# Two feed-forward layers around an attention and state-space mixer with adaptive norms

A Trainium2 kernel in Tile, and a series of changes to it. Each change is traced through the code, then its result is given.

Weights stream through the `raw` ring on the sync DMA queue, and `split_hi` on ScalarE and `split_lo` on VectorE turn each quantum into a high and a low part, which `mm3` multiplies in three matmuls. The first FFN, the mixer projections, attention, the state-space scan, the gates, the output products and the second FFN follow one another, while `pe_fill` and the generator `ssm_prep` slip the modulation vectors and the scan's matrices between them. The eight PSUM banks are tags with one slot each, and many SBUF tags such as `ssm_G0` are handed from one owner to the next. Tile orders conflicting accesses: a new tile of a tag takes its slot at its first write, once every accessor of the old tile is finished. In the gate loop, `events` places the attention and scan work behind numbered gate products.

## The inputs

The reference program's inputs, by name, type and shape:

~~~text
x: float32 [1, 256, 1024]
c: float32 [1, 1024]
w_ada: float32 [1, 1024, 9216]
b_ada: float32 [1, 9216]
norm_ffn1: float32 [1, 1024]
w_ffn1_in: float32 [1, 1024, 5632]
w_ffn1_out: float32 [1, 2816, 1024]
norm_mix: float32 [1, 1024]
w_in: float32 [1, 1024, 4096]
lam_re: float32 [1, 32, 64]
lam_im: float32 [1, 32, 64]
log_dt: float32 [1, 32]
ssm_b_re: float32 [1, 32, 64, 16]
ssm_b_im: float32 [1, 32, 64, 16]
ssm_c_re: float32 [1, 32, 16, 64]
ssm_c_im: float32 [1, 32, 16, 64]
ssm_d: float32 [1, 512]
w_glu: float32 [1, 512, 512]
b_glu: float32 [1, 512]
w_br_att: float32 [1, 512, 1024]
w_br_ssm: float32 [1, 512, 1024]
w_out: float32 [1, 1024, 1024]
norm_ffn2: float32 [1, 1024]
w_ffn2_in: float32 [1, 1024, 5632]
w_ffn2_out: float32 [1, 2816, 1024]
norm_final: float32 [1024]
~~~

## The kernel

This version passes the check below. Parts that the changes do not touch are left out, as marked.

~~~python
import math
from collections import deque
from contextlib import ExitStack
import concourse.bass as bass
import concourse.tile as tile
from concourse import mybir
from concourse._compat import with_exitstack
from concourse.masks import make_identity
F32 = mybir.dt.float32
F32R = mybir.dt.float32r
I32 = mybir.dt.int32
AF = mybir.ActivationFunctionType
ALU = mybir.AluOpType
S = 256
D = 1024
FF = 2816
KD = D // 128
NPAIR = FF // 256
HEADS = 8
SCALE = 0.125
EPS = 1e-6
MAGIC = 12582912.0
NC4 = S // 4
NRAW = 4
LATE = 6
NSPLIT = 5
AHEAD = 4
FILL_DELAY = 4
PUMP = 1
MIX_ADA = (0, 0, 1, 1, 1, 1, 1, 1, 1, 1, 1, 1, 1, 1)
HOLD = 3
RAWS = 2
KTILES = 7
WARM = (10, 0, 2, 2, 4)
HOOKS = ((3, 6, 7, 9), (6, 9, 10, 11))
ORDERED = 2
E_ = mybir.EngineType
MAN = None
STREAMED = ("h_hi", "h_lo", "big0", "big1", "ssm_L", "ssm_Pr", "ssm_Pi")
FILL = (
    ("ones", "cols0", "ada0", "ada1", "ada2", "ada3", "ada4"),
    ("ident", "cols", "ada5", "ada6", "ada7", "ada8", "dq", "ldt"),
# ... lines 43 to 46 left out
PADW = 32
WN = 128
@with_exitstack
def kernel_body(ctx, tc, T, out):
    nc = tc.nc
    parts = {}
    def part(name):
        parts[name] = ctx.enter_context(tc.tile_pool(name=name, bufs=1))
        return parts[name]
    part("const")
    place = {}
    for i in range(5):
        for t in (STREAMED if i == 0 else ()) + (f"a{i}",):
            place[t] = f"str{i}"
        for t in FILL[i] if i < 4 else ():
            place[t] = f"fill{i}"
    part("str0").tile([128, PAD0 // 4], F32, name="pad0")
# ... lines 64 to 68 left out
    part("wts").tile([128, PADW // 4], F32, name="padw")
    place.update(w_hi="wts", w_lo="wts")
    pool = part("pool")
    class Const:
        def tile(self, shape, dt, name):
            return parts[place.get(name, "const")].tile(shape, dt, name=name)
    const = Const()
    psum = ctx.enter_context(tc.tile_pool(name="psum", bufs=1, space=bass.MemoryType.PSUM))
    def bank(i):
        return psum.tile([128, 512], F32, tag=f"bank{i}", name=f"bank{i}")
    def sb(tag, shape, dt=F32, bufs=1, name=None):
        return parts[place.get(tag, "pool")].tile(shape, dt, tag=tag, name=name or tag, bufs=bufs)
    x, w_ada, w_in = T["x"], T["w_ada"][0], T["w_in"][0]
    NFF = FF // 128
    raw_items = []
    quanta = []
    def add_unit(view, srcs, halves):
        raw_items.append(("w", view, srcs))
        for f in halves:
            quanta.append((len(raw_items) - 1, f))
    def in_unit(w, c0):
        add_unit(
            [KD, 256], [(slice(None), w[:, c0:c0 + 256].rearrange("(k p) c -> p k c", p=128))],
            [lambda r: r[:, :, 0:128], lambda r: r[:, :, 128:256]],
        )
    def two_unit(w, c0, c1):
        add_unit(
            [KD, 256],
            [(slice(128 * i, 128 * i + 128), w[:, c:c + 128].rearrange("(k p) c -> p k c", p=128))
             for i, c in enumerate((c0, c1))],
            [lambda r: r[:, :, 0:128], lambda r: r[:, :, 128:256]],
        )
    def row_unit(w, k0):
        add_unit(
            [2, D], [(slice(None), w[k0 * 128:(k0 + 2) * 128, :].rearrange("(k p) c -> p k c", p=128))],
            [lambda r: r[:, 0:1, :], lambda r: r[:, 1:2, :]],
        )
    def ada_unit(v, j):
        raw_items.append(("a", [2, D], [(
            slice(None),
            w_ada[j * 256:(j + 1) * 256, v * D:(v + 1) * D].rearrange("(k p) c -> p k c", p=128),
        )], v, j))
    def ada_block(b):
        raw_items.append(("b", [KD, 256], [
            (slice(128 * n, 128 * n + 128),
             w_ada[:, v * D + b * 128:v * D + (b + 1) * 128].rearrange("(k p) c -> p k c", p=128))
            for n, v in enumerate((1, 0))
        ]))
    def ffn_plan(first):
        if first:
            pairs = [(first,)] + [(j, j + 1) for j in range(first + 1, NFF, 2)]
            outs = [2, 2, 4] + [2] * (len(pairs) - 3)
        else:
            pairs = [(j, j + 1) for j in range(0, NFF, 2)]
            outs = [0] + [2] * (len(pairs) - 1)
        plan, o = [], 0
        for p, n in zip(pairs, outs):
            plan.append(("in", p))
            for _ in range(min(n, NFF - HOLD - o)):
                plan.append(("out", o))
                o += 1
        while o < NFF - HOLD:
            plan.append(("out", o))
            o += 1
        return plan
    def ffn_units(w_gu, w_down, first, spread):
        spread = deque(spread)
        units = []
        if first:
            fc = first * 128
            for kb in range(KD):
                ada_block(kb)
                src = w_gu[kb * 128:(kb + 1) * 128, :].rearrange("p (g f) -> p g f", g=2)[:, :, 0:fc]
                add_unit([2, fc], [(slice(None), src)], [lambda r: r[:, 0:1, :], lambda r: r[:, 1:2, :]])
        for kind, a in ffn_plan(first) + [("out", o) for o in range(NFF - HOLD, NFF)]:
            if kind == "in":
                if len(a) == 2:
                    units.append(lambda a=a: in_unit(w_gu, a[0] * 128))
                    units.append(lambda a=a: in_unit(w_gu, FF + a[0] * 128))
                else:
                    units.append(lambda a=a: two_unit(w_gu, a[0] * 128, FF + a[0] * 128))
            elif a % 2 == 0:
                units.append(lambda a=a: row_unit(w_down, a))
        total, put, room = len(spread), 0, len(units) - 5
        for n, u in enumerate(units):
            u()
            while put < total and put * room < total * (n + 1):
                ada_unit(*spread.popleft())
                put += 1
    ffn_units(T["w_ffn1_in"][0], T["w_ffn1_out"][0], KTILES, [(v, j) for v in (2, 4, 3) for j in range(4)])
    mix_ada = deque((v, j) for v in (5, 7, 6) for j in range(4))
    def mix_sprinkle(n=1):
        for _ in range(n):
            if mix_ada:
                ada_unit(*mix_ada.popleft())
    def quarter_units(w, n):
        for j in range(n):
            add_unit(
                [4, 512], [(slice(None), w[:, j * 512:(j + 1) * 512].rearrange("(k p) c -> p k c", p=128))],
                [lambda r: r[:, :, 0:256], lambda r: r[:, :, 256:512]],
            )
    def v_units():
        for j in range(2):
            add_unit(
                [4, 512], [(slice(None), w_in[j * 512:(j + 1) * 512, 1024:1536].rearrange("(k p) c -> p k c", p=128))],
                [lambda r: r[:, 0:2, :], lambda r: r[:, 2:4, :]],
            )
    for n, c0 in enumerate((0, 256, 512, 768, 1536, 1792)):
        if n == 4:
            v_units()
        in_unit(w_in, c0)
        mix_sprinkle(MIX_ADA[n])
    for j in range(8):
        in_unit(w_in, 2048 + 256 * j)
        mix_sprinkle(MIX_ADA[6 + j])
    quarter_units(T["w_glu"][0], 1)
    quarter_units(T["w_br_att"][0], 2)
    quarter_units(T["w_br_ssm"][0], 2)
    for j in range(4):
        row_unit(T["w_out"][0], 2 * j)
    assert not mix_ada
    ffn_units(T["w_ffn2_in"][0], T["w_ffn2_out"][0], 0, [(8, j) for j in range(4)])
    state = {"loaded": 0, "split": 0, "q": 0, "bank": 3}
    done = set()
    raw_tiles = {}
    split_tiles = {}
    acc = {}
    pe_fill = deque()
    def load():
        while state["loaded"] < len(raw_items) and (state["loaded"] < NRAW or state["loaded"] - NRAW in done):
            i = state["loaded"]
            a, b = raw_items[i][1]
            r = sb("raw", [128, 2048], bufs=NRAW)[:, 0:a * b].rearrange("p (a b) -> p a b", a=a)
            for cs, src in raw_items[i][2]:
                nc.sync.dma_start(out=r[:, :, cs], in_=src)
            raw_tiles[i] = r
            state["loaded"] += 1
    def consume_ada(i):
        v, j = raw_items[i][3:]
        r = raw_tiles.pop(i)
        if j == 0:
            acc[v] = sb("acc", [128, D], bufs=2)
        a = acc[v]
        for k in range(2):
            cs = csil[:, 2 * j + k, 0:1]
            if j == 0 and k == 0:
                nc.vector.tensor_scalar(a, r[:, k, :], cs, None, op0=ALU.mult)
            else:
                nc.vector.scalar_tensor_tensor(out=a, in0=r[:, k, :], scalar=cs, in1=a, op0=ALU.mult, op1=ALU.add)
        if j == 3:
            ada_done(v)
    def finish(i):
        done.add(i)
        load()
    def run_ada(i):
        while i < len(raw_items) and raw_items[i][0] == "a" and i not in done:
            consume_ada(i)
            finish(i)
            i += 1
    def split_hi(k):
        i, view = quanta[k]
        r = view(raw_tiles[i])
        a, b = r.shape[1:]
        hi = sb("w_hi", [128, 1024], F32R, bufs=NSPLIT)[:, 0:a * b].rearrange("p (a b) -> p a b", a=a)
        nc.scalar.copy(hi, r)
        state["split"] += 1
        return k, r, hi
    def split_lo(k, r, hi):
        i = quanta[k][0]
        a, b = r.shape[1:]
        lo = sb("w_lo", [128, 1024], F32R, bufs=NSPLIT)[:, 0:a * b].rearrange("p (a b) -> p a b", a=a)
        nc.vector.tensor_tensor(out=lo, in0=r, in1=hi.bitcast(F32), op=ALU.subtract)
        split_tiles[k] = (hi, lo)
        if k + 1 == len(quanta) or quanta[k + 1][0] != i:
            raw_tiles.pop(i)
            finish(i)
            run_ada(i + 1)
    def ensure_split(q):
        while state["split"] <= min(q, len(quanta) - 1) and quanta[state["split"]][0] in raw_tiles:
            split_lo(*split_hi(state["split"]))
    def fill(force=False):
        if pe_fill and (force or pe_fill[0][0] <= state["q"]):
            pe_fill.popleft()[1]()
    def nextq(ahead=AHEAD):
        q = state["q"]
        state["q"] += 1
        ensure_split(q + ahead)
        assert q in split_tiles
        return split_tiles.pop(q)
    def mm3(o, st, mv, first, last):
        nc.tensor.matmul(o, st[0], mv[0], start=first, stop=False)
        nc.tensor.matmul(o, st[0], mv[1], start=False, stop=False)
        nc.tensor.matmul(o, st[1], mv[0], start=False, stop=last)
    rows = [const.tile([n, 128], F32, name=f"rows{i}") for i, n in enumerate((8, 80, 56))]
# ... lines 263 to 269 left out
    def small_loads():
        r0 = 0
        for nm in ("lam_re", "lam_im"):
            nc.gpsimd.dma_start(out=rows[2][r0:r0 + 16, :], in_=T[nm][0].rearrange("(i g) p -> i (g p)", g=2))
            r0 += 16
        for nm, n in (("norm_mix", 8), ("norm_ffn2", 8), ("ssm_d", 4), ("b_glu", 4)):
            nc.gpsimd.dma_start(out=rows[2][r0:r0 + n, :], in_=T[nm].rearrange("o (k p) -> (o k) p", p=128))
            r0 += n
        nc.gpsimd.dma_start(out=ldt2, in_=T["log_dt"].rearrange("o (i g) -> (o g) i", g=2))
    ones = const.tile([128, 128], F32, name="ones")
    nc.vector.memset(ones, 1.0)
    one1 = ones[:, 0:1]
    mhalf = const.tile([128, 2], F32, name="mhalf")
    nc.vector.memset(mhalf, -0.5)
    ident = const.tile([128, 128], F32, name="ident")
    make_identity(nc, ident)
    csil = const.tile([128, KD, 32], F32, name="csil")
    nc.gpsimd.memset(csil, 0.0)
    xT = const.tile([128, KD, S], F32, name="xT")
    ldt2 = const.tile([2, 16], F32, name="ldt2")
    sel = const.tile([2, 2, 64], F32, name="sel")
    cols0 = const.tile([128, 80], F32, name="cols0")
    cols = const.tile([128, 56], F32, name="cols")
    bada = cols0[:, 0:72].rearrange("p (v k) -> p v k", k=KD)
    ldt = const.tile([128, 16], F32, name="ldt")
    norm_cols = {1: cols0[:, 72:80], 4: cols[:, 32:40], 7: cols[:, 40:48]}
    hbglu = const.tile([128, 4], F32, name="hbglu")
    dq = const.tile([128, 16], F32, name="dq")
    lam_r, lam_i = cols[:, 0:16], cols[:, 16:32]
    def small_inputs():
        p = bank(7)
        nc.tensor.transpose(p[:, 0:56], rows[2], ident[0:56, 0:56])
        nc.tensor.matmul(p[:, 64:80], sel.rearrange("k a b -> k (a b)"), ldt2, start=True, stop=True)
        nc.vector.tensor_copy(cols, p[:, 0:56])
        nc.vector.tensor_copy(ldt, p[:, 64:80])
        nc.vector.tensor_scalar(hbglu, cols[:, 52:56], 0.5, None, op0=ALU.mult)
        dv = dq.rearrange("p (j n) -> p j n", n=4)
        for n in range(4):
            nc.scalar.copy(dv[96:128, :, n], cols[32 * n:32 * n + 32, 48:52])
    ada = {v: const.tile([128, KD], F32, name=f"ada{v}") for v in range(9)}
    def ada_cols(v, p, ks):
        o, b, g = ada[v][:, ks], bada[:, v, ks], norm_cols[v][:, ks] if v in norm_cols else None
        if len(p.shape) == 3:
            o, b, g = (z if z is None else z.rearrange("p (q n) -> p q n", n=2) for z in (o, b, g))
        if v in norm_cols:
            nc.vector.scalar_tensor_tensor(out=o, in0=p, scalar=1.0, in1=b, op0=ALU.add, op1=ALU.add)
            nc.vector.tensor_tensor(out=o, in0=o, in1=g, op=ALU.mult)
        else:
            nc.vector.tensor_tensor(out=o, in0=p, in1=b, op=ALU.add)
            if v % 3 == 2:
                nc.vector.tensor_scalar(o, o, 0.5, None, op0=ALU.mult)
    def spacer():
        p = bank(state["bank"])
        nc.tensor.transpose(p[:, 0:8], rows[0], ident[0:8, 0:8])
    def ada_done(v):
        a = acc.pop(v)
        def sums():
            p = bank(state["bank"])
            for q in range(4):
                nc.tensor.matmul(
                    p[32 * q:32 * q + 32, 0:256], ones[:, 0:32], a[:, q * 256:(q + 1) * 256], start=True, stop=True,
                    tile_position=(0, 32 * q),
                )
            rs = sb("ada_rows", [128, 256])
            nc.scalar.copy(rs, p[:, 0:256])
            pe_fill.appendleft((state["q"] + 1, lambda: turn_rows(rs)))
        def turn_rows(rs):
            p = bank(state["bank"])
            for n in range(2):
                nc.tensor.transpose(p[:, n * 128:n * 128 + 128], rs[:, n * 128:(n + 1) * 128], ident)
            ada_cols(v, p[:, 0:256].rearrange("p (n q c) -> p q n c", n=2, q=4)[:, :, :, 0], slice(0, KD))
            pe_fill.appendleft((state["q"] + 1, spacer))
        pe_fill.append((state["q"] + FILL_DELAY, sums))
    block_sb = {}
    def ada_block_mm(b):
        i = 2 * b
        r = raw_tiles.pop(i)
        p = bank(7)
        for k in range(KD):
            q = 32 * (k % 4)
            nc.tensor.matmul(
                p[q:q + 32, 0:256], csil[:, k, :], r[:, k, :], start=(k < 4), stop=(k >= 4), tile_position=(0, q)
            )
        finish(i)
        a = sb("acc", [128, 256], bufs=2)
        nc.scalar.copy(a, p[:, 0:256])
        block_sb[b] = a
    def ada_block_cols(b):
        a = block_sb.pop(b)
        p = bank(7)
        for n in range(2):
            nc.tensor.matmul(p[:, n:n + 1], a[:, n * 128:(n + 1) * 128], one1, start=True, stop=True)
        ks = slice(b, b + 1)
        ada_cols(1, p[:, 0:1], ks)
        ada_cols(0, p[:, 1:2], ks)
    def rstd_of(sums):
        r = sb("rstd", [128, 4], bufs=2)
        nc.vector.tensor_scalar(r[:, 0:2], sums, 1.0 / D, EPS, op0=ALU.mult, op1=ALU.add)
        nc.gpsimd.tensor_tensor(out=r[:, 2:4], in0=r[:, 0:2], in1=mhalf, op=ALU.pow)
        return r[:, 2:4]
    def rstd_rows(r, p):
        dg = sb("diag", [128, S])
        nc.vector.tensor_tensor(
            out=dg.rearrange("p (t c) -> p t c", t=2), in0=ident.unsqueeze(1).to_broadcast([128, 2, 128]),
            in1=r.unsqueeze(2).to_broadcast([128, 2, 128]), op=ALU.mult,
        )
        nc.tensor.matmul(p[:, 0:S], ones, dg, start=True, stop=True)
        return p[:, 0:S]
    def new_h():
        return sb("h_hi", [128, KD, S], F32R), sb("h_lo", [128, KD, S], F32R)
    def make_h(h, l, rb, ks):
        A, B = ada[3 * l + 1], ada[3 * l]
        pend = []
        def low():
            k, t = pend.pop(0)
            nc.vector.scalar_tensor_tensor(
                out=h[1][:, k, :], in0=t, scalar=B[:, k:k + 1], in1=h[0][:, k, :].bitcast(F32),
                op0=ALU.add, op1=ALU.subtract,
            )
        for k in ks:
            t = sb("h_t", [128, S], bufs=3)
            nc.vector.scalar_tensor_tensor(
                out=t, in0=xT[:, k, :], scalar=A[:, k:k + 1], in1=rb, op0=ALU.mult, op1=ALU.mult
# ... lines 393 to 399 left out
    def hk(h, k):
        return h[0][:, k, :], h[1][:, k, :]
    def tile_b(o, w, h, nk, c0=0):
        hi, lo = w
        for k in range(nk):
            mm3(o, (hi[:, k, c0:c0 + 128], lo[:, k, c0:c0 + 128]), hk(h, k), k == 0, k == nk - 1)
    def out_banks():
        bs = [bank(4 + j) for j in range(4)]
        return [bs[j // 2][:, (j % 2) * S:(j % 2) * S + S] for j in range(KD)]
    def proj_mm(ob, w, a, j, first, last):
        mm3_o = ob[j]
        wj = (w[0][:, 0, j * 128:(j + 1) * 128], w[1][:, 0, j * 128:(j + 1) * 128])
        nc.tensor.matmul(mm3_o, wj[0], a[0], start=first and j % 2 == 0, stop=False)
        nc.tensor.matmul(mm3_o, wj[0], a[1], start=False, stop=False)
        nc.tensor.matmul(mm3_o, wj[1], a[0], start=False, stop=last and j % 2 == 1)
    def tail_group(g, ob, ws, acts, gate):
        js = (2 * g, 2 * g + 1)
        for n in range(HOLD):
            for j in js:
                proj_mm(ob, ws[n], acts[n], j, False, n == HOLD - 1)
        def add():
            for j in js:
                nc.vector.scalar_tensor_tensor(
                    out=xT[:, j, :], in0=ob[j], scalar=gate[:, j:j + 1], in1=xT[:, j, :], op0=ALU.mult, op1=ALU.add
                )
        return add
    def add_to(o, a):
        nc.vector.tensor_tensor(out=o, in0=o, in1=a, op=ALU.add)
    def square(g, sq):
        nc.scalar.activation(sq, xT[:, 2 * g:2 * g + 2, :], AF.Square)
    def token_sums(p, parts, first=True, last=True):
        for n, z in enumerate(parts):
            for t in range(2):
                nc.tensor.matmul(
                    p[:, t:t + 1], z[:, t * 128:(t + 1) * 128], one1, start=(first and n == 0 and t == 0),
                    stop=(last and n == len(parts) - 1 and t == 1),
                )
        return p[:, 0:2]
    def proj_tail(ob, ws, acts, gate, each):
        sq = sb("h_lo", [128, KD // 2, 2, S])
        for g in range(KD // 2):
            tail_group(g, ob, ws, acts, gate)()
            each(g)
            square(g, sq[:, g])
            if g == 2:
                add_to(sq[:, 0], sq[:, 1])
                add_to(sq[:, 0], sq[:, 2])
        add_to(sq[:, 0], sq[:, 3])
        return lambda: [sq[:, 0, n, :] for n in range(2)]
# ... lines 449 to 473 left out
    XW = S + 2
    def raw_rows(l, first_tag):
        A, B = ada[3 * l + 1], ada[3 * l]
# ... lines 477 to 484 left out
        def each(g):
            for n in range(2):
                j = 2 * g + n
                hi, lo = xg[g][:, n, 0, 0:S], xg[g][:, n, 1, 0:S]
                nc.scalar.activation(hi, xT[:, j, :], AF.Copy, scale=A[:, j:j + 1])
                stt(lo, xT[:, j, :], A[:, j:j + 1], hi.bitcast(F32), ALU.mult, ALU.subtract)
        return xg, each
    def raw_pair(xg, bs, ahead=AHEAD, mid=None, late=None):
        w = [nextq(ahead)]
        if mid:
            mid()
        w.append(nextq(ahead))
        for k in range(KD):
            if late and k == LATE:
                late()
            for (hi, lo), b in zip(w, bs):
                x_hi, x_lo = xg[k // 2][:, k % 2, 0], xg[k // 2][:, k % 2, 1]
                mm3(b[:, 0:XW], (hi[:, k, :], lo[:, k, :]), (x_hi, x_lo), k == 0, k == KD - 1)
    turn = ExitStack()
    def act_tile(g):
        return sb(f"a{g % 5}", [128, 2, 2, S], F32R)
    def ffn_evac(dst, pg, pu, f):
        hi, lo = dst[:, :, 0, :], dst[:, :, 1, :]
        nc.scalar.activation(f, pg, AF.Silu)
        nc.vector.tensor_tensor(out=f, in0=f, in1=pu, op=ALU.mult)
        nc.scalar.copy(hi, f)
        nc.vector.tensor_tensor(out=lo, in0=f, in1=hi.bitcast(F32), op=ALU.subtract)
    def evac_tile(g):
        return sb(("silu", "act_f")[g % 2], [128, 2, S])
    def ffn(h, gate, first, step, each, prepare=None, raw=None, final=False):
        acts = {}
        ng = 0 if first else 4
# ... lines 517 to 590 left out
    def small(name, shape=P16):
        return const.tile(list(shape), F32, name=name)
    scr_n = iter(range(1000))
    def tt(o, a, b, op):
        nc.vector.tensor_tensor(out=o, in0=a, in1=b, op=op)
    def stt(o, a, s, b, op0, op1):
        nc.vector.scalar_tensor_tensor(out=o, in0=a, scalar=s, in1=b, op0=op0, op1=op1)
    def ts1(o, a, s0, op0, s1=None, op1=None):
        if op1 is None:
            nc.vector.tensor_scalar(o, a, s0, None, op0=op0)
        else:
            nc.vector.tensor_scalar(o, a, s0, s1, op0=op0, op1=op1)
    def scratch(n):
        return [const.tile(P16, F32, name=f"scr{next(scr_n)}") for _ in range(n)]
# ... lines 605 to 627 left out
    PI_A = 3.140625
    PI_B = 0.0009670257568359375
    PI_C = 6.277114152908325e-07
# ... lines 631 to 662 left out
    def together(*gens):
        gens = list(gens)
        while gens:
            for g in list(gens):
                if next(g, gens) is gens:
                    gens.remove(g)
                else:
                    yield
    def cmul(o_r, o_i, a_r, a_i, b_r, b_i, tmp):
        tt(o_r, a_r, b_r, ALU.mult)
        tt(tmp, a_i, b_i, ALU.mult)
        yield
        tt(o_i, a_r, b_i, ALU.mult)
        tt(o_r, o_r, tmp, ALU.subtract)
        yield
        tt(tmp, a_i, b_r, ALU.mult)
        tt(o_i, o_i, tmp, ALU.add)
        yield
    def csq(o_r, o_i, a_r, a_i):
        t, = scratch(1)
        tt(t, a_i, a_i, ALU.mult)
        stt(o_i, a_r, 2.0, a_i, ALU.mult, ALU.mult)
        tt(o_r, a_r, a_r, ALU.mult)
        tt(o_r, o_r, t, ALU.subtract)
# ... lines 687 to 691 left out
    def ssm_loads():
        for i, nm in enumerate(("ssm_b_re", "ssm_b_im")):
            nc.sync.dma_start(out=b_raw[i], in_=T[nm][0].rearrange("(i g) p c -> (g p) i c", g=2))
        for i, nm in enumerate(("ssm_c_re", "ssm_c_im")):
            nc.sync.dma_start(out=c_raw[i][:, :, 0, :], in_=T[nm][0].rearrange("(j g) c p -> (g c) j p", g=8))
            nc.gpsimd.tensor_copy(c_raw[i][:, :, 1, :], c_raw[i][:, :, 0, :])
    def bc(a, n):
        return a.unsqueeze(2).to_broadcast([128, 16, n])
    Gp = [sb(f"big{i}", [128, 16, 4, 2, 16]) for i in range(2)]
    def ssm_prep():
# ... lines 702 to 733 left out
        R = sb("ssm_R", [128, 16, NC4])
        yield
        yield
        nc.scalar.copy(R, bc(mag, NC4))
        nc.gpsimd.memset(R[:, :, 0:1], 0.0)
        ssm["R"] = R
        yield
        pw = pcs
        def place(dst, tau, srcs):
            for d, s in zip(dst, srcs):
                for g in range(2):
                    nc.scalar.copy(d[64 * g:64 * g + 64, :, tau, g, :], s[64 * g:64 * g + 64])
# ... lines 746 to 749 left out
            yield from cmul(nxt[0], nxt[1], cur[0], cur[1], bc(a_r, 16), bc(a_i, 16), ptmp)
            place(Gp, 4 - n, cur)
            cur = nxt
            yield
        yield
        place(Gp, 0, cur)
        prep_ok[0] = False
        yield
        yield
        yield
        Cc = pcs[1]
        for i in range(2):
            p = bank(3)
            for j in range(4):
                nc.tensor.transpose(
                    p[:, j * 128:(j + 1) * 128], c_raw[i][:, j].rearrange("p a b -> p (a b)"), ident
                )
            pv = p.rearrange("p (i g c) -> p i g c", g=2, c=16)
            for g in range(2):
                rs = slice(64 * g, 64 * g + 64)
                for d in (Cc[i][rs], Cm[i][rs, :, g, :]):
                    nc.scalar.activation(d, pv[rs, :, g, :], AF.Copy, scale=-1.0 if i else 1.0)
            yield
        G = [sb(f"ssm_G{i}", [128, 16, 128]) for i in range(2)]
        for i in range(2):
            for q in range(4):
                p = bank(2 + q % 2)
                for n in range(4):
                    nc.tensor.transpose(
                        p[:, n * 128:(n + 1) * 128],
                        Gp[i][:, 4 * q + n].rearrange("p t g c -> p (t g c)"), ident,
                    )
                nc.scalar.copy(
                    G[i][:, 4 * q:4 * q + 4, :].rearrange("p a b -> p (a b)"), p
                )
                yield
        ssm["G"] = G
        p = bank(3)
        for j in range(4):
            for n in range(2):
                for q in range(4):
                    nc.tensor.matmul(
                        p[32 * q:32 * q + 32, j * 128:(j + 1) * 128],
                        Cm[n][:, 4 * j + q].rearrange("p g c -> p (g c)"),
                        Gp[n][:, 4 * j + q].rearrange("p t g c -> p (t g c)"),
                        start=(n == 0), stop=(n == 1), tile_position=(0, 32 * q),
                    )
        kt = b_buf.rearrange("p a b c -> p (a b c)")[:, 0:512]
        nc.scalar.copy(kt, p)
        yield
# ... lines 800 to 804 left out
        L = ssm_L
        pq = p.rearrange("p (i c) -> p i c", c=32)
        k0 = sb("ssm_U", [128, 16, 32])
        hi = slice(96, 128)
        tt(k0[hi], ident[hi, 96:128].unsqueeze(1).to_broadcast([32, 16, 32]),
           dq[hi].unsqueeze(2).to_broadcast([32, 16, 32]), ALU.mult)
        tt(k0[hi], k0[hi], pq[hi], ALU.add)
        for t0 in range(4):
            rs = slice(32 * t0, 32 * t0 + 32)
            for t1 in range(t0, 4):
                s = 3 - (t1 - t0)
                src = k0[hi] if s == 3 else pq[32 * s:32 * s + 32]
                nc.scalar.copy(L[rs, :, t1, :], src)
        ssm["L"] = L
        yield
        H = [sb(f"big{i}", [128, 16, 4, 2, 16]) for i in range(2)]
# ... lines 821 to 842 left out
        E = [(si, co)]
# ... lines 844 to 865 left out
    dist = const.tile([128, S], F32, name="dist")
    def attn_consts():
        di = sb("h_t", [128, S], I32, bufs=3)
        nc.gpsimd.iota(di, pattern=[[-1, S]], base=128, channel_multiplier=1)
        nc.vector.tensor_copy(dist, di)
        nc.gpsimd.affine_select(
            out=dist, in_=dist, compare_op=ALU.is_ge, fill=1.0e32, base=128,
            pattern=[[-1, S]], channel_multiplier=1,
        )
    def prepare(kb, i):
        at = HOOKS[kb == 1]
        if i == at[0]:
# ... lines 878 to 890 left out
    def warm(n):
        for _ in range(n):
            nc.tensor.matmul(warm_p[:, 0:WN], ones, ones[:, 0:1].to_broadcast([128, WN]), start=True, stop=True)
    warm(WARM[0])
    nc.scalar.activation(const.tile([128, 1], F32, name="act0"), one1, AF.Silu)
# ... lines 896 to 898 left out
    ss = const.tile([128, 2], F32, name="ss0")
    xb = [bank(j) for j in range(4)]
    def x_copy(j, engine):
        engine(xT[:, 2 * j:2 * j + 2, :].rearrange("p a b -> p (a b)"), xb[j])
# ... lines 903 to 938 left out
    def step1():
        fill()
        pump(PUMP)
    def pump(n, early=False):
        for _ in range(n):
            if prep_ok[0] or not early:
                next(prep, None)
    xg = []
    def raw_start(l, first_tag):
        g, f = raw_rows(l, first_tag)
        xg[:] = g
        return f
    def scaled(o, p, rb, bias, c):
        nc.vector.tensor_tensor(out=o, in0=p[:, 0:S], in1=rb, op=ALU.mult)
        nc.vector.tensor_copy(bias[:, c:c + 1], p[:, S:S + 1])
    def norm_pair(total, b, bs):
        rb, p = sb("at_bias", [128, S]), bank(b)
        r = rstd_of(token_sums(p, total()))
        dg = sb("diag", [128, S])
        def mid():
            nc.vector.tensor_tensor(
                out=dg.rearrange("p (t c) -> p t c", t=2), in0=ident.unsqueeze(1).to_broadcast([128, 2, 128]),
                in1=r.unsqueeze(2).to_broadcast([128, 2, 128]), op=ALU.mult,
            )
        def late():
            nc.tensor.matmul(p[:, 256:512], ones, dg, start=True, stop=True)
            nc.scalar.copy(rb, p[:, 256:512])
        raw_pair(xg, bs, 2, mid, late)
        turn.close()
        return rb
    total = ffn(h, ada[2], KTILES, step1, lambda: raw_start(1, 2), prepare=prepare)
    qT = sb("qT", [128, 4, S])
    qb = sb("rawb", [128, 8])
    pairs = [[bank(0), bank(1)], [bank(4), bank(5)], [bank(6), bank(7)]]
    raw_pair(xg, pairs[0], 2)
    rb = norm_pair(total, 2, pairs[1])
    for _ in prep:
        pass
    kT = sb("kT", [128, 4, S])
    attn_consts()
    def raw_evac(n):
        for c in range(2):
            j = 2 * n + c
            t = sb("act_f", [128, 2, S])[:, c, :]
            scaled(t, pairs[n][c], rb, qb, j)
            nc.scalar.activation((qT, kT)[j // 4][:, j % 4, :], t, AF.Identity, bias=qb[:, j:j + 1])
    raw_evac(0)
    raw_pair(xg, pairs[2])
    raw_evac(1)
    pairs.append([bank(0), bank(1)])
    raw_pair(xg, pairs[3])
    raw_evac(2)
    raw_evac(3)
    h = new_h()
    make_h(h, 1, rb, range(KD))
    vb = [bank(2), bank(3)]
    vt = [sb(f"v{t}", [128, 512]) for t in range(2)]
    for q in range(4):
        w = nextq()
        for kk in range(2):
            k = 2 * q + kk
            for t in range(2):
                ts = slice(t * 128, (t + 1) * 128)
                mm3(vb[t], (h[0][:, k, ts], h[1][:, k, ts]), (w[0][:, kk, :], w[1][:, kk, :]), k == 0, k == KD - 1)
    for t in range(2):
        nc.scalar.copy(vt[t], vb[t])
    pe_fill.appendleft((0, spacer))
    U = sb("ssm_U", [128, 16, NC4 + 1])
    nc.gpsimd.memset(U[:, :, 0:1], 0.0)
    for j in range(4):
        p = bank(4 + j)[:, 0:S]
        tile_b(p, nextq(), h, KD)
        fill()
        pv = p.rearrange("p (c t) -> p t c", t=4)
        for n in range(4):
            for t in range(4):
                o = U[32 * t:32 * t + 32, 4 * j + n, 1:NC4 + 1]
                i_ = pv[32 * n:32 * n + 32, t, :]
                if t < 2:
                    nc.scalar.copy(o, i_)
                else:
                    nc.vector.tensor_copy(o, i_)
    S_b = {}
    def s_mm(f):
        S_b[f] = (bank(2), bank(3))
        for i in range(8):
            for n in range(2):
                nc.tensor.matmul(
                    S_b[f][n][:, i * 64:(i + 1) * 64], ssm["G"][n][:, 8 * f + i, :],
                    U[:, 8 * f + i, 0:NC4], start=True, stop=True,
                )
    Xs = {}
    scan_b = []
    def scan(f):
        Pr, Pi = (t[:, 8 * f:8 * f + 8, :] for t in ssm["P"])
        Rf = ssm["R"][:, 8 * f:8 * f + 8, :].rearrange("p a b -> p (a b)")
        sr, si = (b.rearrange("p (a b) -> p a b", a=8) for b in S_b[f])
        shp = [128, 8, NC4]
        ac = sb(f"a{f}", [128, 2] + shp[1:])
        a, c = ac[:, 0], ac[:, 1]
        if f == 0:
            scan_b.append(sb("a3", [128, 2] + shp[1:]))
        b = scan_b[0][:, f]
        flat = lambda z: z.rearrange("p a b -> p (a b)")
        tt(a, Pr, sr, ALU.mult)
        tt(b, Pi, si, ALU.mult)
        tt(a, a, b, ALU.add)
        tt(c, Pr, si, ALU.mult)
        tt(b, Pi, sr, ALU.mult)
        tt(c, c, b, ALU.subtract)
        yield
        z = sb("a2", [128, 2] + shp[1:])
        zr, zi = z[:, 0], z[:, 1]
        nc.vector.tensor_tensor_scan(out=flat(zr), data0=Rf, data1=flat(a), initial=0.0, op0=ALU.mult, op1=ALU.add)
        nc.vector.tensor_tensor_scan(out=flat(zi), data0=Rf, data1=flat(c), initial=0.0, op0=ALU.mult, op1=ALU.add)
        xr, xi = a, c
        tt(xr, Pr, zr, ALU.mult)
        yield
        tt(b, Pi, zi, ALU.mult)
        tt(xr, xr, b, ALU.subtract)
        tt(xi, Pr, zi, ALU.mult)
        tt(b, Pi, zr, ALU.mult)
        tt(xi, xi, b, ALU.add)
        Xs[f] = (xr, xi)
        yield
    Y_b = {}
    def y_mm(f, m):
        if m == 0:
            Y_b[f] = bank(2 + f)
        jj, t = divmod(m, 4)
        o = Y_b[f][:, jj * S + t * NC4:jj * S + (t + 1) * NC4]
        for y in range(3):
            for n in range(4):
                i = 4 * jj + n
                ii = 8 * f + i
                if y < 2:
                    st, mv = ssm["H"][y][:, ii, t].rearrange("p g c -> p (g c)"), Xs[f][y][:, i, :]
                else:
                    st, mv = ssm["L"][:, ii, t, :], U[:, ii, 1:NC4 + 1]
                nc.tensor.matmul(
                    o[32 * n:32 * n + 32], st, mv, start=(y == 0), stop=(y == 2), tile_position=(0, 32 * n)
                )
    yg = {}
    def gelu(f):
        if f == 0:
            yt = sb("a2", [128, 4, S])
            yg.update({j: yt[:, j, :] for j in range(4)})
        for j in range(2):
            nc.scalar.activation(
                yg[2 * f + j].rearrange("p (c t) -> p t c", t=4),
                Y_b[f][:, j * S:(j + 1) * S].rearrange("p (t c) -> p t c", t=4), AF.Gelu_apprx_tanh,
            )
    at_s = []
    sc_b = {}
    pn = {}
    ya = []
    pv_b = {}
    def qk_mm(j):
        for i in range(2):
            sc_b[2 * j + i] = bank(6 * i)
        for c, r in ((slice(0, 128), slice(0, 128)), (slice(128, 384), slice(128, 256))):
            for i in range(2):
                o = 64 * i
                nc.tensor.matmul(
                    sc_b[2 * j + i][:, c], qT[o:o + 64, j, r], kT[o:o + 64, j, 0:r.stop], start=True, stop=True
                )
    def softmax(hd):
        p = sc_b.pop(hd)
        bt = sb("at_bias", [128, S])
        nc.scalar.mul(bt, dist, -(2.0 ** -(hd + 1)) / SCALE)
        if not at_s:
            at_s.append(sb("a4", [128, 2, 512]))
        s = at_s[0][:, hd % 2, 0:384]
        st = sb("at_st", [128, 8], bufs=2)
        e = sb("at_e", [128, 384], bufs=2)
        regs = [(slice(0, 128), slice(128, 256)), (slice(128, 384), slice(0, 256))]
        for n, (r, b) in enumerate(regs):
            nc.vector.tensor_tensor_reduce(
                out=s[:, r], in0=bt[:, b], in1=p[:, r], scale=1.0, scalar=-3.0e38,
                op0=ALU.add, op1=ALU.max, accum_out=st[:, n:n + 1],
            )
        nc.vector.tensor_scalar(st[:, 2:4], st[:, 0:2], -SCALE, None, op0=ALU.mult)
        for n, (r, b) in enumerate(regs):
            nc.scalar.activation(
                e[:, r], s[:, r], AF.Exp, bias=st[:, 2 + n:3 + n], scale=SCALE, accum_out=st[:, 4 + n:5 + n]
            )
        nc.vector.reciprocal(st[:, 6:8], st[:, 4:6])
        for n, (r, b) in enumerate(regs):
            nc.vector.tensor_scalar(e[:, r], e[:, r], st[:, 6 + n:7 + n], None, op0=ALU.mult)
        pn[hd] = e
    pts = {}
    def p_t(hd):
        e = pn.pop(hd)
        p = bank(1)
        for n in range(3):
            nc.tensor.transpose(p[:, n * 128:(n + 1) * 128], e[:, n * 128:(n + 1) * 128], ident)
        t = sb(("silu", "act_f")[hd % 2], [128, 384])
        nc.scalar.copy(t[:, 0:256], p[:, 0:256])
        nc.scalar.copy(t[:, 256:384], p[:, 256:384])
        pts[hd] = t
    def pv_mm(hd):
        if hd % 2 == 0:
            return
        j = hd // 2
        p = bank(7)
        pv_b[j] = p
        if not ya:
            ya.extend(sb(n, [128, 4, S], F32R) for n in ("ssm_Pr", "ssm_Pi"))
        for n in range(2):
            for i in (hd - 1, hd):
                o = 64 * (i % 2)
                cs = slice(i * 64, i * 64 + 64)
                if n == 0:
                    nc.tensor.matmul(p[o:o + 64, 0:256], vt[0][:, cs], pts[i][:, 0:256], start=True, stop=False)
                else:
                    nc.tensor.matmul(p[o:o + 64, 128:256], vt[1][:, cs], pts.pop(i)[:, 256:384], start=False, stop=True)
        if hd % 2 == 1:
            pp = pv_b.pop(j)[:, 0:S]
            nc.scalar.copy(ya[0][:, j, :], pp)
            nc.vector.tensor_tensor(out=ya[1][:, j, :], in0=pp, in1=ya[0][:, j, :].bitcast(F32), op=ALU.subtract)
    s_mm(0)
    sg = [scan(0), scan(1)]
    gt = [sb(f"ssm_G{i}", [128, KD, S]) for i in range(2)]
    events = {}
    state["bank"] = 1
    def at(n, f, *a):
        events.setdefault(n, []).append((f, a))
    for j in range(4):
        n = 4 * j
        at(n, qk_mm, j)
        for i in range(2):
            at(n, softmax, 2 * j + i)
            at(n + 1 + i, p_t, 2 * j + i)
            at(n + 3, pv_mm, 2 * j + i)
    for n in range(3):
        at(n, lambda: next(sg[0], None))
        at(n + 2, lambda: next(sg[1], None))
    at(1, s_mm, 1)
    narrow = deque((f, m) for f in range(2) for m in range(8))
    at(12, gelu, 0)
    at(13, gelu, 1)
    for n in range(16):
        g, j = divmod(n, 8)
        p = bank(4 + n % 2)[:, 0:S]
        hi, lo = nextq()
        for k in range(KD):
            mm3(p, (hi[:, k, :], lo[:, k, :]), hk(h, k), k == 0, k == KD - 1)
            if n > 5 and k % 3 == 1 and narrow:
                y_mm(*narrow.popleft())
        nc.scalar.activation(gt[g][:, j, :], p, AF.Tanh, scale=0.5)
        for f, a in events.get(n, []):
            f(*a)
        fill()
    yy = (sb("h_hi", [128, KD, S], F32R), sb("h_lo", [128, KD, S], F32R))
    yh = [y[:, 0:4, :] for y in yy]
    ys = [y[:, 4:8, :] for y in yy]
    for j in range(4):
        nc.scalar.copy(yh[0][:, j, :], yg[j])
        nc.vector.tensor_tensor(out=yh[1][:, j, :], in0=yg[j], in1=yh[0][:, j, :].bitcast(F32), op=ALU.subtract)
    def glu():
        for q in range(2):
            p = bank(2 + q)
            w = nextq()
            tgs = sb(f"a{q}", [128, 2, S])
            for c in range(2):
                tile_b(p[:, c * S:(c + 1) * S], w, yh, 4, c * 128)
# ... lines 1205 to 1223 left out
    for q in range(4):
# ... lines 1225 to 1229 left out
        p3 = p.rearrange("p (a b) -> p a b", a=2)
        js = slice(2 * q, 2 * q + 2)
        mt = sb(f"a{3 + q % 2}", [128, 2, S])
        stt(mt, gt[1][:, js, :], 1.0, p3, ALU.add, ALU.mult)
        tt(m1[:, js, :], m1[:, js, :], mt, ALU.add)
        nc.scalar.copy(mg[0][:, js, :], m1[:, js, :])
        tt(mg[1][:, js, :], m1[:, js, :], mg[0][:, js, :].bitcast(F32), ALU.subtract)
    state["bank"] = 3
    ob = out_banks()
    for k in range(KD - HOLD):
# ... lines 1240 to 1252 left out
    nf = const.tile([128, KD], F32, name="nf")
    def final_gain():
        p = bank(3)
        nc.tensor.transpose(p[:, 0:KD], rows[0], ident[0:8, 0:8])
        nc.vector.tensor_copy(nf, p[:, 0:KD])
# ... lines 1258 to 1302 left out
_INS = ["x", "c", "w_ada", "b_ada", "norm_ffn1", "w_ffn1_in", "w_ffn1_out", "norm_mix", "w_in",
# ... lines 1304 to 1306 left out
_OUTS = [((1, 256, 1024), "float32")]
def kernel(**inputs):
# ... lines 1309 to 1315 left out
    for name in _INS:
        a = _np.ascontiguousarray(inputs[name])
        arrays[f"in_{name}_dram"] = a
        args[name] = nc.dram_tensor(f"in_{name}_dram", a.shape, _mybir.dt.from_np(a.dtype), kind="ExternalInput").ap()
    outs = []
    for i, (shape, dtype) in enumerate(_OUTS):
        dt = _mybir.dt.from_np(_np.dtype(dtype))
        outs.append(nc.dram_tensor(f"out_{i}_dram", shape, dt, kind="ExternalOutput").ap())
# ... lines 1324 to 1328 left out
~~~

## The check

Each version is built for the chip and then run in the instruction-level simulator with its race detector on. The run must end, and the outputs must be finite and agree with the reference within bounds. A version can fail by a data race (a PSUM bank conflict among them), a semaphore race, a deadlock, NaN or inf, wrong values, a read of memory that it has not written, or a refusal by the build. The simulator fills memory that was never written with NaN and refuses most reads of bytes that still belong to an earlier tile. Tile gives a tile its slot at its first write; tiles of one tag take their slots in the order in which the code first writes them, while other ready work may be reordered; a deadlock over slots is found when the kernel is built.

## Change 1, to the kernel above

~~~diff
--- before.py
+++ after.py
@@ -139,7 +139,9 @@
             for kb in range(KD):
                 ada_block(kb)
                 src = w_gu[kb * 128:(kb + 1) * 128, :].rearrange("p (g f) -> p g f", g=2)[:, :, 0:fc]
-                add_unit([2, fc], [(slice(None), src)], [lambda r: r[:, 0:1, :], lambda r: r[:, 1:2, :]])
+                raw_items.append(("s", kb, src))
+                for n in range(2):
+                    quanta.append((len(raw_items) - 1, lambda r, n=n: r[n]))
         for kind, a in ffn_plan(first) + [("out", o) for o in range(NFF - HOLD, NFF)]:
             if kind == "in":
                 if len(a) == 2:
@@ -194,13 +196,33 @@
     split_tiles = {}
     acc = {}
     pe_fill = deque()
+    held = {}
     def load():
-        while state["loaded"] < len(raw_items) and (state["loaded"] < NRAW or state["loaded"] - NRAW in done):
+        while state["loaded"] < len(raw_items):
             i = state["loaded"]
-            a, b = raw_items[i][1]
-            r = sb("raw", [128, 2048], bufs=NRAW)[:, 0:a * b].rearrange("p (a b) -> p a b", a=a)
-            for cs, src in raw_items[i][2]:
-                nc.sync.dma_start(out=r[:, :, cs], in_=src)
+            item = raw_items[i]
+            own = item[0] == "s"
+            ring = held.setdefault(own, [])
+            size = 4 if own else NRAW
+            if len(ring) >= size and ring[-size] not in done:
+                break
+            ring.append(i)
+            if own:
+                slot, src = item[1] % 4, item[2]
+                fc = src.shape[2]
+                if slot < 2:
+                    r = [sb(f"a{1 + 2 * slot + n}", [128, 1, fc]) for n in range(2)]
+                    for n in range(2):
+                        nc.sync.dma_start(out=r[n], in_=src[:, n:n + 1, :])
+                else:
+                    g = sb(f"ssm_G{slot - 2}", [128, 2, fc])
+                    nc.sync.dma_start(out=g, in_=src)
+                    r = [g[:, n:n + 1, :] for n in range(2)]
+            else:
+                a, b = item[1]
+                r = sb("raw", [128, 2048], bufs=NRAW)[:, 0:a * b].rearrange("p (a b) -> p a b", a=a)
+                for cs, src in item[2]:
+                    nc.sync.dma_start(out=r[:, :, cs], in_=src)
             raw_tiles[i] = r
             state["loaded"] += 1
     def consume_ada(i):
@@ -338,7 +360,7 @@
             for n in range(2):
                 nc.tensor.transpose(p[:, n * 128:n * 128 + 128], rs[:, n * 128:(n + 1) * 128], ident)
             ada_cols(v, p[:, 0:256].rearrange("p (n q c) -> p q n c", n=2, q=4)[:, :, :, 0], slice(0, KD))
-            pe_fill.appendleft((state["q"] + 1, spacer))
+            pe_fill.append((state["q"] + 2, spacer))
         pe_fill.append((state["q"] + FILL_DELAY, sums))
     block_sb = {}
     def ada_block_mm(b):
@@ -759,7 +781,7 @@
         yield
         Cc = pcs[1]
         for i in range(2):
-            p = bank(3)
+            p = bank(2)
             for j in range(4):
                 nc.tensor.transpose(
                     p[:, j * 128:(j + 1) * 128], c_raw[i][:, j].rearrange("p a b -> p (a b)"), ident
@@ -773,7 +795,7 @@
         G = [sb(f"ssm_G{i}", [128, 16, 128]) for i in range(2)]
         for i in range(2):
             for q in range(4):
-                p = bank(2 + q % 2)
+                p = bank(2)
                 for n in range(4):
                     nc.tensor.transpose(
                         p[:, n * 128:(n + 1) * 128],
@@ -784,7 +806,7 @@
                 )
                 yield
         ssm["G"] = G
-        p = bank(3)
+        p = bank(2)
         for j in range(4):
             for n in range(2):
                 for q in range(4):
@@ -1093,15 +1115,12 @@
     pn = {}
     ya = []
     pv_b = {}
-    def qk_mm(j):
-        for i in range(2):
-            sc_b[2 * j + i] = bank(6 * i)
-        for c, r in ((slice(0, 128), slice(0, 128)), (slice(128, 384), slice(128, 256))):
-            for i in range(2):
-                o = 64 * i
-                nc.tensor.matmul(
-                    sc_b[2 * j + i][:, c], qT[o:o + 64, j, r], kT[o:o + 64, j, 0:r.stop], start=True, stop=True
-                )
+    def qk_mm(hd):
+        j, o = hd // 2, 64 * (hd % 2)
+        p = bank(0)
+        sc_b[hd] = p
+        nc.tensor.matmul(p[:, 0:128], qT[o:o + 64, j, 0:128], kT[o:o + 64, j, 0:128], start=True, stop=True)
+        nc.tensor.matmul(p[:, 128:384], qT[o:o + 64, j, 128:256], kT[o:o + 64, j, :], start=True, stop=True)
     def softmax(hd):
         p = sc_b.pop(hd)
         bt = sb("at_bias", [128, S])
@@ -1163,13 +1182,12 @@
     state["bank"] = 1
     def at(n, f, *a):
         events.setdefault(n, []).append((f, a))
-    for j in range(4):
-        n = 4 * j
-        at(n, qk_mm, j)
-        for i in range(2):
-            at(n, softmax, 2 * j + i)
-            at(n + 1 + i, p_t, 2 * j + i)
-            at(n + 3, pv_mm, 2 * j + i)
+    for hd in range(8):
+        n = 2 * hd - (hd > 6)
+        at(n, qk_mm, hd)
+        at(n, softmax, hd)
+        at(n + 1, p_t, hd)
+        at(n + 2, pv_mm, hd)
     for n in range(3):
         at(n, lambda: next(sg[0], None))
         at(n + 2, lambda: next(sg[1], None))
@@ -1179,7 +1197,7 @@
     at(13, gelu, 1)
     for n in range(16):
         g, j = divmod(n, 8)
-        p = bank(4 + n % 2)[:, 0:S]
+        p = bank(4 + n % 3)[:, 0:S]
         hi, lo = nextq()
         for k in range(KD):
             mm3(p, (hi[:, k, :], lo[:, k, :]), hk(h, k), k == 0, k == KD - 1)
~~~

This change moves the first FFN weight slices from the `raw` ring into `a1`–`a4` and `ssm_G0`/`ssm_G1`, shifts `ssm_prep` to `bank(2)`, and schedules attention per head. Two things are to be checked: whether `load()` reuses each borrowed tile only after its last reader and before later owners write, and whether every head's `bank(0)`, `at_e` and `pts` data survives until its last read.

`load()` lets a fifth `"s"` item through only when `ring[-size]`, four slices back, is in `done`. With `slot = item[1] % 4`, slice 4 takes the tags `a1` and `a2` of slice 0. `finish(i)` runs in `split_lo` behind the subtraction that reads the second half, and each tag has one slot, so the new DMA follows every split of the old slice. An `act_tile` is filled by `ffn_evac`, whose `AF.Silu` needs all eight row blocks summed, and the copies into `G` wait for the slice's release. No unread slice is overwritten.

`softmax(hd)` directly follows `qk_mm(hd)`, at steps 0, 2, …, 12 and 13, so the next `bank(0)` tile waits for both reads. `p_t(hd)` reads `at_e` ahead of the next `softmax`; at step 13 head 6's `p_t` is registered first. `pts` of heads 0 and 1 is read by `pv_mm(1)` at step 4, and head 2 writes `silu` at 5; heads 4 and 5 are read at 12, head 6 writes at 13. The last `pv_mm` falls on step 15, inside the loop.

Verdict: it passes the check.

Result: the version passed the check.

## Change 2, on top of change 1

~~~diff
--- before.py
+++ after.py
@@ -27,7 +27,7 @@
 AHEAD = 4
 FILL_DELAY = 4
 PUMP = 1
-MIX_ADA = (0, 0, 1, 1, 1, 1, 1, 1, 1, 1, 1, 1, 1, 1)
+MIX_ADA = (0, 0, 1, 1, 1, 1, 0, 0, 0, 0, 1, 1, 1, 1)
 HOLD = 3
 RAWS = 2
 KTILES = 7
@@ -154,11 +154,13 @@
         total, put, room = len(spread), 0, len(units) - 5
         for n, u in enumerate(units):
             u()
-            while put < total and put * room < total * (n + 1):
+            while put < total and put * room < (
+                total * (n + 1) if total < 16 else max(12 * (n + 1), 20 * (n + 1) - 4 * room)
+            ):
                 ada_unit(*spread.popleft())
                 put += 1
-    ffn_units(T["w_ffn1_in"][0], T["w_ffn1_out"][0], KTILES, [(v, j) for v in (2, 4, 3) for j in range(4)])
-    mix_ada = deque((v, j) for v in (5, 7, 6) for j in range(4))
+    ffn_units(T["w_ffn1_in"][0], T["w_ffn1_out"][0], KTILES, [(v, j) for v in (2, 4, 3, 5) for j in range(4)])
+    mix_ada = deque((v, j) for v in (7, 6) for j in range(4))
     def mix_sprinkle(n=1):
         for _ in range(n):
             if mix_ada:
@@ -1024,7 +1026,18 @@
                 mm3(vb[t], (h[0][:, k, ts], h[1][:, k, ts]), (w[0][:, kk, :], w[1][:, kk, :]), k == 0, k == KD - 1)
     for t in range(2):
         nc.scalar.copy(vt[t], vb[t])
+    S_b = {}
+    def s_mm(f):
+        S_b[f] = (bank(2), bank(3))
+        for i in range(8):
+            for n in range(2):
+                nc.tensor.matmul(
+                    S_b[f][n][:, i * 64:(i + 1) * 64], ssm["G"][n][:, 8 * f + i, :],
+                    U[:, 8 * f + i, 0:NC4], start=True, stop=True,
+                )
     pe_fill.appendleft((0, spacer))
+    gates = ExitStack()
+    gates.enter_context(tc.manual_schedule(engines={E_.PE}))
     U = sb("ssm_U", [128, 16, NC4 + 1])
     nc.gpsimd.memset(U[:, :, 0:1], 0.0)
     for j in range(4):
@@ -1040,15 +1053,8 @@
                     nc.scalar.copy(o, i_)
                 else:
                     nc.vector.tensor_copy(o, i_)
-    S_b = {}
-    def s_mm(f):
-        S_b[f] = (bank(2), bank(3))
-        for i in range(8):
-            for n in range(2):
-                nc.tensor.matmul(
-                    S_b[f][n][:, i * 64:(i + 1) * 64], ssm["G"][n][:, 8 * f + i, :],
-                    U[:, 8 * f + i, 0:NC4], start=True, stop=True,
-                )
+        if j == 2:
+            s_mm(0)
     Xs = {}
     scan_b = []
     def scan(f):
@@ -1115,12 +1121,15 @@
     pn = {}
     ya = []
     pv_b = {}
-    def qk_mm(hd):
-        j, o = hd // 2, 64 * (hd % 2)
-        p = bank(0)
-        sc_b[hd] = p
-        nc.tensor.matmul(p[:, 0:128], qT[o:o + 64, j, 0:128], kT[o:o + 64, j, 0:128], start=True, stop=True)
-        nc.tensor.matmul(p[:, 128:384], qT[o:o + 64, j, 128:256], kT[o:o + 64, j, :], start=True, stop=True)
+    def qk_mm(j):
+        for i in range(2):
+            sc_b[2 * j + i] = bank(6 * i)
+        for c, r in ((slice(0, 128), slice(0, 128)), (slice(128, 384), slice(128, 256))):
+            for i in range(2):
+                o = 64 * i
+                nc.tensor.matmul(
+                    sc_b[2 * j + i][:, c], qT[o:o + 64, j, r], kT[o:o + 64, j, 0:r.stop], start=True, stop=True
+                )
     def softmax(hd):
         p = sc_b.pop(hd)
         bt = sb("at_bias", [128, S])
@@ -1148,7 +1157,7 @@
     pts = {}
     def p_t(hd):
         e = pn.pop(hd)
-        p = bank(1)
+        p = bank((1, 7)[hd % 2])
         for n in range(3):
             nc.tensor.transpose(p[:, n * 128:(n + 1) * 128], e[:, n * 128:(n + 1) * 128], ident)
         t = sb(("silu", "act_f")[hd % 2], [128, 384])
@@ -1175,38 +1184,40 @@
             pp = pv_b.pop(j)[:, 0:S]
             nc.scalar.copy(ya[0][:, j, :], pp)
             nc.vector.tensor_tensor(out=ya[1][:, j, :], in0=pp, in1=ya[0][:, j, :].bitcast(F32), op=ALU.subtract)
-    s_mm(0)
     sg = [scan(0), scan(1)]
     gt = [sb(f"ssm_G{i}", [128, KD, S]) for i in range(2)]
     events = {}
     state["bank"] = 1
     def at(n, f, *a):
         events.setdefault(n, []).append((f, a))
-    for hd in range(8):
-        n = 2 * hd - (hd > 6)
-        at(n, qk_mm, hd)
-        at(n, softmax, hd)
-        at(n + 1, p_t, hd)
-        at(n + 2, pv_mm, hd)
+    at(2, s_mm, 1)
     for n in range(3):
         at(n, lambda: next(sg[0], None))
         at(n + 2, lambda: next(sg[1], None))
-    at(1, s_mm, 1)
+    for j in range(4):
+        for i in range(2):
+            at(3 * j + 5, p_t, 2 * j + i)
+            at(min(3 * j + 7, 15), pv_mm, 2 * j + i)
+    for j in range(4):
+        at(3 * j + 2, qk_mm, j)
+        for i in range(2):
+            at(3 * j + 2, softmax, 2 * j + i)
     narrow = deque((f, m) for f in range(2) for m in range(8))
-    at(12, gelu, 0)
-    at(13, gelu, 1)
+    at(11, gelu, 0)
+    at(14, gelu, 1)
     for n in range(16):
         g, j = divmod(n, 8)
-        p = bank(4 + n % 3)[:, 0:S]
+        p = bank((4, 5, 7, 1)[n] if n < 4 else 4 + n % 2)[:, 0:S]
         hi, lo = nextq()
         for k in range(KD):
             mm3(p, (hi[:, k, :], lo[:, k, :]), hk(h, k), k == 0, k == KD - 1)
-            if n > 5 and k % 3 == 1 and narrow:
+            if n > 7 and k % 3 == 1 and narrow:
                 y_mm(*narrow.popleft())
         nc.scalar.activation(gt[g][:, j, :], p, AF.Tanh, scale=0.5)
         for f, a in events.get(n, []):
             f(*a)
         fill()
+    gates.close()
     yy = (sb("h_hi", [128, KD, S], F32R), sb("h_lo", [128, KD, S], F32R))
     yh = [y[:, 0:4, :] for y in yy]
     ys = [y[:, 4:8, :] for y in yy]
~~~

This change fixes the PE order from the U projections through the gate loop, issues `s_mm(0)` at `j == 2`, and rearranges attention, banks and the ada units. Two things are to be checked: whether `s_mm(0)` reads only written `U` columns and its banks coexist with `fill()`, and whether gate products keep finding free banks until `s_mm(1)` releases `ssm_G0`/`ssm_G1` to `gt`.

Pass `j` writes `U[32 * t:32 * t + 32, 4 * j + n, 1:NC4 + 1]` for four `n` and four `t`, and the memset writes column 0. `s_mm(0)` reads indices 0–7, columns 0–63, which passes 0 and 1 have filled on all 128 partitions. U products use banks 4–7, `s_mm(0)` banks 2 and 3. A fill at `j == 3` asks for `bank(3)` behind `s_mm(0)`; that slot frees when the first step of `scan(0)` has read `S_b[0]` on VectorE, which needs no later PE instruction. The PE waits and resumes.

`s_mm(1)` heads the events of step 2, so in PE order gates 0, 1 and 2 stand ahead of it, in banks 4, 5 and 7. Their `AF.Tanh` must wait, because `gt[0]` takes `ssm_G0`, last read by `s_mm(1)`. Three products hold three different banks, and fills here use `bank(1)`. `s_mm(1)` gets banks 2 and 3 after the reads by `scan(0)` and any copy to `rs`. It then releases `ssm_G0` and `ssm_G1`, and the waiting gates drain before banks 4 and 5 return.

Verdict: it passes the check.

Result: the version passed the check.

## Change 3, on top of change 2

~~~diff
--- before.py
+++ after.py
@@ -27,7 +27,7 @@
 AHEAD = 4
 FILL_DELAY = 4
 PUMP = 1
-MIX_ADA = (0, 0, 1, 1, 1, 1, 0, 0, 0, 0, 1, 1, 1, 1)
+MIX_ADA = (0, 0, 1, 1, 1, 1, 1, 1, 1, 1, 1, 1, 1, 1)
 HOLD = 3
 RAWS = 2
 KTILES = 7
@@ -154,13 +154,11 @@
         total, put, room = len(spread), 0, len(units) - 5
         for n, u in enumerate(units):
             u()
-            while put < total and put * room < (
-                total * (n + 1) if total < 16 else max(12 * (n + 1), 20 * (n + 1) - 4 * room)
-            ):
+            while put < total and put * room < total * (n + 1):
                 ada_unit(*spread.popleft())
                 put += 1
-    ffn_units(T["w_ffn1_in"][0], T["w_ffn1_out"][0], KTILES, [(v, j) for v in (2, 4, 3, 5) for j in range(4)])
-    mix_ada = deque((v, j) for v in (7, 6) for j in range(4))
+    ffn_units(T["w_ffn1_in"][0], T["w_ffn1_out"][0], KTILES, [(v, j) for v in (2, 4, 3) for j in range(4)])
+    mix_ada = deque((v, j) for v in (5, 7, 6) for j in range(4))
     def mix_sprinkle(n=1):
         for _ in range(n):
             if mix_ada:
@@ -1053,8 +1051,15 @@
                     nc.scalar.copy(o, i_)
                 else:
                     nc.vector.tensor_copy(o, i_)
-        if j == 2:
-            s_mm(0)
+    S_b = {}
+    def s_mm(f):
+        S_b[f] = (bank(2), bank(3))
+        for i in range(8):
+            for n in range(2):
+                nc.tensor.matmul(
+                    S_b[f][n][:, i * 64:(i + 1) * 64], ssm["G"][n][:, 8 * f + i, :],
+                    U[:, 8 * f + i, 0:NC4], start=True, stop=True,
+                )
     Xs = {}
     scan_b = []
     def scan(f):
@@ -1157,7 +1162,7 @@
     pts = {}
     def p_t(hd):
         e = pn.pop(hd)
-        p = bank((1, 7)[hd % 2])
+        p = bank(1)
         for n in range(3):
             nc.tensor.transpose(p[:, n * 128:(n + 1) * 128], e[:, n * 128:(n + 1) * 128], ident)
         t = sb(("silu", "act_f")[hd % 2], [128, 384])
@@ -1184,30 +1189,36 @@
             pp = pv_b.pop(j)[:, 0:S]
             nc.scalar.copy(ya[0][:, j, :], pp)
             nc.vector.tensor_tensor(out=ya[1][:, j, :], in0=pp, in1=ya[0][:, j, :].bitcast(F32), op=ALU.subtract)
+    s_mm(0)
     sg = [scan(0), scan(1)]
     gt = [sb(f"ssm_G{i}", [128, KD, S]) for i in range(2)]
     events = {}
     state["bank"] = 1
     def at(n, f, *a):
         events.setdefault(n, []).append((f, a))
+    qk_mm(0)
+    for i in range(2):
+        softmax(i)
     at(2, s_mm, 1)
     for n in range(3):
         at(n, lambda: next(sg[0], None))
         at(n + 2, lambda: next(sg[1], None))
     for j in range(4):
+        n = 3 * j + (j > 0)
         for i in range(2):
-            at(3 * j + 5, p_t, 2 * j + i)
-            at(min(3 * j + 7, 15), pv_mm, 2 * j + i)
-    for j in range(4):
-        at(3 * j + 2, qk_mm, j)
+            at(n + 3 + i, p_t, 2 * j + i)
+            at(n + 5, pv_mm, 2 * j + i)
+    for j in range(1, 4):
+        n = 3 * j + 1
+        at(n, qk_mm, j)
         for i in range(2):
-            at(3 * j + 2, softmax, 2 * j + i)
+            at(n, softmax, 2 * j + i)
     narrow = deque((f, m) for f in range(2) for m in range(8))
     at(11, gelu, 0)
     at(14, gelu, 1)
     for n in range(16):
         g, j = divmod(n, 8)
-        p = bank((4, 5, 7, 1)[n] if n < 4 else 4 + n % 2)[:, 0:S]
+        p = bank(4 + n % 2)[:, 0:S]
         hi, lo = nextq()
         for k in range(KD):
             mm3(p, (hi[:, k, :], lo[:, k, :]), hk(h, k), k == 0, k == KD - 1)
~~~

This change restores the earlier ada distribution, moves `s_mm(0)` after the U loop, starts attention before the gate loop, and uses banks 4 and 5 for gates. Two things are to be checked: whether `sums` and `turn_rows` can share `bank(1)` with `p_t` in the fixed PE order, and whether gate banks can be evacuated into `gt` before the PE reaches `s_mm(1)`, the last reader of `ssm["G"]`.

`state["bank"] = 1` puts `sums` and `turn_rows` in `bank(1)`, the bank that `p_t` names, and the tag has one slot. The copy to `rs` empties `sums`, `ada_cols` empties `turn_rows`, and two `nc.scalar.copy` calls empty `p_t`. None of these waits on a later PE instruction, and the first `p_t` stands at step 3. The users take turns.

Gate `n` writes `bank(4 + n % 2)`, so gates 0, 1 and 2 use banks 4, 5 and 4. The only reader of a gate product is its `AF.Tanh` into `gt`. `gt[0]` has the tag `ssm_G0`, whose one slot belongs to `ssm["G"][0]` until `at(2, s_mm, 1)` has read it. Events of step 2 are traced behind gate 2's matmuls, and `tc.manual_schedule(engines={E_.PE})` keeps that order.

Gate 2's first matmul needs the slot of `bank4`, held by gate 0. Gate 0 leaves through its `AF.Tanh`, the first write of `gt[0]`, which needs `ssm_G0`. That slot frees after `s_mm(1)`, which the PE reaches only past gate 2. The circle is closed and the build deadlocks.

Verdict: it deadlocks.

Result: the version deadlocked.

~~~text
DeadlockException: Deadlock detected!
Tile ssm_G0_3694 (needed by I-3756, InstActivation from kernel.py::1227) is waiting for a slot of tag 'ssm_G0' (without tag= or offset=, a tile's tag is its name) of pool 'pool' (bufs=1); all of that tag's slots are held by ssm_G0_1428.
Tile bank4_3810 (needed by I-3815, InstMatmult from kernel.py::281) is waiting for a slot of tag 'bank4' (without tag= or offset=, a tile's tag is its name) of pool 'psum' (bufs=1); all of that tag's slots are held by bank4_3727.
Tile w_hi_3873 (needed by I-3874, InstTensorCopy from kernel.py::255) is waiting for a slot of tag 'w_hi' (without tag= or offset=, a tile's tag is its name) of pool 'wts' (bufs=5); all of that tag's slots are held by w_hi_3574, w_hi_3619, w_hi_3728, w_hi_3771, w_hi_3811.
[cut]
~~~

## Change 4, on top of change 2

~~~diff
--- before.py
+++ after.py
@@ -27,7 +27,7 @@
 AHEAD = 4
 FILL_DELAY = 4
 PUMP = 1
-MIX_ADA = (0, 0, 1, 1, 1, 1, 0, 0, 0, 0, 1, 1, 1, 1)
+MIX_ADA = (0, 0, 1, 1, 1, 1, 1, 1, 1, 1, 1, 1, 1, 1)
 HOLD = 3
 RAWS = 2
 KTILES = 7
@@ -154,13 +154,11 @@
         total, put, room = len(spread), 0, len(units) - 5
         for n, u in enumerate(units):
             u()
-            while put < total and put * room < (
-                total * (n + 1) if total < 16 else max(12 * (n + 1), 20 * (n + 1) - 4 * room)
-            ):
+            while put < total and put * room < total * (n + 1):
                 ada_unit(*spread.popleft())
                 put += 1
-    ffn_units(T["w_ffn1_in"][0], T["w_ffn1_out"][0], KTILES, [(v, j) for v in (2, 4, 3, 5) for j in range(4)])
-    mix_ada = deque((v, j) for v in (7, 6) for j in range(4))
+    ffn_units(T["w_ffn1_in"][0], T["w_ffn1_out"][0], KTILES, [(v, j) for v in (2, 4, 3) for j in range(4)])
+    mix_ada = deque((v, j) for v in (5, 7, 6) for j in range(4))
     def mix_sprinkle(n=1):
         for _ in range(n):
             if mix_ada:
@@ -1026,15 +1024,6 @@
                 mm3(vb[t], (h[0][:, k, ts], h[1][:, k, ts]), (w[0][:, kk, :], w[1][:, kk, :]), k == 0, k == KD - 1)
     for t in range(2):
         nc.scalar.copy(vt[t], vb[t])
-    S_b = {}
-    def s_mm(f):
-        S_b[f] = (bank(2), bank(3))
-        for i in range(8):
-            for n in range(2):
-                nc.tensor.matmul(
-                    S_b[f][n][:, i * 64:(i + 1) * 64], ssm["G"][n][:, 8 * f + i, :],
-                    U[:, 8 * f + i, 0:NC4], start=True, stop=True,
-                )
     pe_fill.appendleft((0, spacer))
     gates = ExitStack()
     gates.enter_context(tc.manual_schedule(engines={E_.PE}))
@@ -1053,8 +1042,15 @@
                     nc.scalar.copy(o, i_)
                 else:
                     nc.vector.tensor_copy(o, i_)
-        if j == 2:
-            s_mm(0)
+    S_b = {}
+    def s_mm(f):
+        S_b[f] = (bank(2), bank(3))
+        for i in range(8):
+            for n in range(2):
+                nc.tensor.matmul(
+                    S_b[f][n][:, i * 64:(i + 1) * 64], ssm["G"][n][:, 8 * f + i, :],
+                    U[:, 8 * f + i, 0:NC4], start=True, stop=True,
+                )
     Xs = {}
     scan_b = []
     def scan(f):
@@ -1184,12 +1180,16 @@
             pp = pv_b.pop(j)[:, 0:S]
             nc.scalar.copy(ya[0][:, j, :], pp)
             nc.vector.tensor_tensor(out=ya[1][:, j, :], in0=pp, in1=ya[0][:, j, :].bitcast(F32), op=ALU.subtract)
+    s_mm(0)
     sg = [scan(0), scan(1)]
     gt = [sb(f"ssm_G{i}", [128, KD, S]) for i in range(2)]
     events = {}
     state["bank"] = 1
     def at(n, f, *a):
         events.setdefault(n, []).append((f, a))
+    qk_mm(0)
+    for i in range(2):
+        softmax(i)
     at(2, s_mm, 1)
     for n in range(3):
         at(n, lambda: next(sg[0], None))
@@ -1207,7 +1207,7 @@
     at(14, gelu, 1)
     for n in range(16):
         g, j = divmod(n, 8)
-        p = bank((4, 5, 7, 1)[n] if n < 4 else 4 + n % 2)[:, 0:S]
+        p = bank(4 + n % 2)[:, 0:S]
         hi, lo = nextq()
         for k in range(KD):
             mm3(p, (hi[:, k, :], lo[:, k, :]), hk(h, k), k == 0, k == KD - 1)
~~~

This change restores the earlier ada distribution, moves `s_mm(0)` after the U loop, adds `qk_mm(0)` and two `softmax` calls before the gate loop, and alternates gate banks 4 and 5. Two things are to be checked: whether the `qk_mm(0)` event still registered at step 2 leaves `pn` and `at_e` consistent, and whether gate products before `s_mm(1)` get banks while `gt` awaits `ssm_G0`/`ssm_G1`.

`qk_mm(0)` is now traced twice: ahead of the loop, and by `at(3 * j + 2, qk_mm, j)` with `j` = 0. Each call stores fresh `bank(0)` and `bank(6)` tiles in `sc_b`, and each `softmax` pops one, so no key is missing. The second pass recomputes the same values and overwrites `pn[0]` and `pn[1]`; the first two `at_e` tiles end with their scaling on VectorE and hand on both slots. This is wasted work, but consistent.

Ahead of `s_mm(1)` at step 2 the fixed PE order holds gates 0, 1 and 2, and `bank(4 + n % 2)` gives them banks 4, 5 and 4. Gate 2's first matmul waits for the one slot of `bank4`, which gate 0 keeps until its `AF.Tanh` has read it. That Tanh is the first write of `gt[0]` and waits for the one slot of `ssm_G0`, kept by `ssm["G"][0]`. Its last reader is `s_mm(1)`, traced behind gate 2, and the PE cannot pass gate 2. Each member waits for the next, so the build finds a deadlock.

Verdict: it deadlocks.

Result: the version deadlocked.

~~~text
DeadlockException: Deadlock detected!
Tile ssm_G0_3694 (needed by I-3756, InstActivation from kernel.py::1216) is waiting for a slot of tag 'ssm_G0' (without tag= or offset=, a tile's tag is its name) of pool 'pool' (bufs=1); all of that tag's slots are held by ssm_G0_1428.
Tile bank4_3810 (needed by I-3815, InstMatmult from kernel.py::281) is waiting for a slot of tag 'bank4' (without tag= or offset=, a tile's tag is its name) of pool 'psum' (bufs=1); all of that tag's slots are held by bank4_3727.
Tile at_bias_3888 (needed by I-3889, InstActivation from kernel.py::1132) is waiting for a slot of tag 'at_bias' (without tag= or offset=, a tile's tag is its name) of pool 'pool' (bufs=1); all of that tag's slots are held by at_bias_3876.
[cut]
~~~
